# A change to a kernel

A Trainium2 kernel in raw Bass. Each change is traced through the code before it is run; then its result is given, and at the end why.

## The inputs

From the reference program:

~~~python
D_MODEL = 2048
BATCH = 1
SEQ = 256
DEPTH = 1
HEAD_DIM = 128
N_HEADS = D_MODEL // HEAD_DIM
H_A = N_HEADS // 2
H_B = N_HEADS - H_A
D_A = H_A * HEAD_DIM
D_B = H_B * HEAD_DIM
D_PROJ = 3 * D_A + 3 * D_B + H_B
DILATED_PATTERNS = ((128, 1), (512, 4), (2048, 16))
NUM_BUCKETS = 32
MAX_DISTANCE = 2048
FOX_BLOCK = 128
D_FF = ((8 * D_MODEL // 3 + 127) // 128) * 128
RMS_EPS = 1e-6
NEG_INF = -1e30
ATTN_SCALE = HEAD_DIM ** -0.5
kernel_name = "hybrid_dilated_fox_macaron"
_drawn_inputs = setup_inputs
def setup_inputs(seed: int = 0) -> dict:
    key = jax.random.key(seed)
    ks = jax.random.split(key, 17)
    f32 = jnp.float32
    def gain(k, shape):
        return (1.0 + 0.02 * jax.random.normal(k, shape)).astype(f32)
    x = jax.random.normal(ks[0], (BATCH, SEQ, D_MODEL), f32)
    ffn1_norm = gain(ks[1], (DEPTH, D_MODEL))
    ffn1_w_in = jax.random.normal(ks[2], (DEPTH, D_MODEL, 2 * D_FF), f32) * D_MODEL ** -0.5
    ffn1_w_out = jax.random.normal(ks[3], (DEPTH, D_FF, D_MODEL), f32) * D_FF ** -0.5
    mix_norm = gain(ks[4], (DEPTH, D_MODEL))
    w_in = jax.random.normal(ks[5], (DEPTH, D_MODEL, D_PROJ), f32) * D_MODEL ** -0.5
    q_norm_a = gain(ks[6], (DEPTH, HEAD_DIM))
    k_norm_a = gain(ks[7], (DEPTH, HEAD_DIM))
    q_norm_b = gain(ks[8], (DEPTH, HEAD_DIM))
    k_norm_b = gain(ks[9], (DEPTH, HEAD_DIM))
    forget_bias = (jnp.linspace(1.0, 4.0, H_B, dtype=f32)[None, :]
                   + 0.1 * jax.random.normal(ks[10], (DEPTH, H_B), f32))
    rel_bias_table = 0.5 * jax.random.normal(ks[11], (NUM_BUCKETS, H_A), f32)
    w_out = jax.random.normal(ks[12], (DEPTH, D_A + D_B, D_MODEL), f32) * (D_A + D_B) ** -0.5
    ffn2_norm = gain(ks[13], (DEPTH, D_MODEL))
    ffn2_w_in = jax.random.normal(ks[14], (DEPTH, D_MODEL, 2 * D_FF), f32) * D_MODEL ** -0.5
    ffn2_w_out = jax.random.normal(ks[15], (DEPTH, D_FF, D_MODEL), f32) * D_FF ** -0.5
    return {"x": x, "ffn1_norm": ffn1_norm, "ffn1_w_in": ffn1_w_in, "ffn1_w_out": ffn1_w_out,
            "mix_norm": mix_norm, "w_in": w_in, "q_norm_a": q_norm_a, "k_norm_a": k_norm_a,
            "q_norm_b": q_norm_b, "k_norm_b": k_norm_b, "forget_bias": forget_bias,
            "rel_bias_table": rel_bias_table, "w_out": w_out, "ffn2_norm": ffn2_norm,
            "ffn2_w_in": ffn2_w_in, "ffn2_w_out": ffn2_w_out}
def setup_inputs(seed=0):
    import zlib
    import numpy as np
    out = dict(_drawn_inputs(seed))
    spreads = {}
    factors = {'ffn1_norm': 6.069,
     'mix_norm': 6.224,
     'q_norm_a': 8.0,
     'k_norm_a': 8.0,
     'q_norm_b': 8.0,
     'k_norm_b': 8.0,
     'ffn2_norm': 7.337}
    for name, (base, spread) in spreads.items():
        noise = np.random.default_rng([zlib.crc32(name.encode()), seed]).standard_normal(out[name].shape)
        drawn = base * np.exp(spread * noise) if base else spread * noise
        out[name] = __import__('jax').numpy.asarray(drawn.astype(out[name].dtype))
    for name, factor in factors.items():
        out[name] = (out[name] * factor).astype(out[name].dtype)
    return out
~~~

## The kernel

This version passes the check below. Parts that the changes do not touch are left out, as marked.

~~~python
import math
from contextlib import ExitStack
import numpy as np
import concourse.bass as bass
from concourse import mybir
P = 128
D_MODEL, SEQ, HEAD_DIM = 2048, 256, 128
D_FF = ((8 * D_MODEL // 3 + 127) // 128) * 128
KT = D_MODEL // P
FT = D_FF // P
TB = SEQ // P
H_A = H_B = 8
N_HEADS = H_A + H_B
D_A = H_A * HEAD_DIM
EPS = 1e-6
SCALE = HEAD_DIM ** -0.5
MASKED = -1e30
NUM_BUCKETS, MAX_DISTANCE = 32, 2048
PATTERNS = ((128, 1), (512, 4), (2048, 16))
VEC = 384
HALF = KT // 2
OUT_TILES = [min(KT, FT - KT * t) for t in range(3)]
RAW_SLOTS, HALF_SLOTS = 3, 4
UNROLL = 6
FFN_IN = [0, 0]
FFN_OUT = [0, 0]
FFN_OUT[0] = 2 * FT
HEADS = FFN_OUT[0] + 3 * KT
W_OUT = HEADS + 3 * N_HEADS
FFN_IN[1] = W_OUT + KT
FFN_OUT[1] = FFN_IN[1] + 2 * FT
END = FFN_OUT[1] + 3 * KT
B_FFN_IN, B_FFN_OUT = [0, 0], [0, 0]
B_FFN_OUT[0] = 2 * FT
B_HEADS = B_FFN_OUT[0] + KT
B_W_OUT = B_HEADS + 3 * N_HEADS
# ... lines 37 to 39 left out
    def __init__(self, off, reg=None, step=0):
        self.off, self.reg, self.step = off, reg, step
    def __add__(self, k):
        return Count(self.off + k, self.reg, self.step)
    def __sub__(self, k):
        return self + (-k)
    def __mul__(self, k):
        return Count(self.off * k, self.reg, self.step * k)
    def __floordiv__(self, k):
        assert self.step % k == 0
        return Count(self.off // k, self.reg, self.step // k)
    def __mod__(self, k):
        assert self.step % k == 0
        return self.off % k
    def exists(self):
        return self.off >= 0
    def value(self):
        return self.off if self.reg is None or not self.step else self.reg * self.step + self.off
def wait(eng, sem, count):
    if isinstance(count, int):
        count = Count(count)
    assert count.reg is None or count.off >= 0
    if count.reg is None and count.off <= 0:
        return
    eng.wait_ge(sem, count.value())
def cols(index, size):
    return bass.ds((index * size).value(), size)
def layer(nc, io, out):
    f32, f32r = mybir.dt.float32, mybir.dt.float32r
    ALU, ACT, AX = mybir.AluOpType, mybir.ActivationFunctionType, mybir.AxisListType
    ctx = ExitStack()
    with ctx:
        base = -(-nc.sbuf_base // 64) * 64
        place = [base]
        def sb(name, shape, dtype=f32):
            size = -(-int(np.prod(shape[1:])) * 4 // 32) * 32
            t = nc.alloc_sbuf_tensor_at(name, shape, dtype, offset=place[0])
            place[0] += size
            return t
# ... lines 79 to 81 left out
        raw = sb("raw", [P, RAW_SLOTS, KT, P])
        whi = sb("whi", [P, HALF_SLOTS, HALF, P], f32r)
        wlo = sb("wlo", [P, HALF_SLOTS, HALF, P], f32r)
        main = sb("main", [P, 2, SEQ])
        total = sb("total", [P, 2, SEQ])
# ... lines 87 to 142 left out
        def ps(name):
            return ctx.enter_context(nc.psum_tensor(name, [P, 512], f32))
# ... lines 145 to 149 left out
        scratch = nc.dram_tensor("bias_vectors", (H_A, P, VEC), f32).ap()
        def sem(name):
            return ctx.enter_context(nc.semaphore(name))
        raw_full = [sem(f"raw_full{s}") for s in range(RAW_SLOTS)]
        weights_hi, weights_lo, weights_used = sem("weights_hi"), sem("weights_lo"), sem("weights_used")
        main_copied, block_summed = sem("main_copied"), sem("block_summed")
        gate_scaled, silu_done, up_scaled, act_done, act_hi, act_ready = (
# ... lines 157 to 179 left out
        vN_psum, vN_ready, logit_psum, logit_ready, max_ready, nmax_ready, exp_ready = (
            sem(n) for n in ("vN_psum", "vN_ready", "logit_psum", "logit_ready", "max_ready", "nmax_ready", "exp_ready"))
        den_ready, rden_ready, prob_ready, probT_psum, probT_ready, o_psum, mix_hi, mix_ready = (
            sem(n) for n in ("den_ready", "rden_ready", "prob_ready", "probT_psum", "probT_ready", "o_psum", "mix_hi", "mix_ready"))
        ost_psum, ost_ready = sem("ost_psum"), sem("ost_ready")
        stored = [sem("stored0"), sem("stored1")]
        def x_tile(j):
            return xT[:, cols(j, SEQ)]
        def x_split(j, part):
            return xs[:, bass.ds(j.value(), 1), part, :].rearrange("p a s -> p (a s)")
        def d_tile(head, lo, hi):
            at = (head // 2 + (H_A if head % 2 else 0)) * (3 * P)
            return dmat[:, bass.ds((at + lo).value(), hi - lo)]
        def mix_tile(head, part):
            at = head // 2 + (H_A if head % 2 else 0)
            return mix[:, bass.ds(at.value(), 1), part, :].rearrange("p a s -> p (a s)")
        def half_tiles(h_in_block):
            t, half = h_in_block // 2, h_in_block % 2
            return min(HALF, OUT_TILES[t] - HALF * half)
        block = ctx.enter_context(nc.Block())
        @block.sync
        def _(sp):
            def piece(n, src, tiles=KT):
                wait(sp, weights_lo, (n - RAW_SLOTS + 1) * 2)
                sp.dma_start(raw[:, n % RAW_SLOTS, 0:tiles, :], src).then_inc(raw_full[n % RAW_SLOTS], 16)
            sp.dma_start(gain_rows[:], io["ffn1_norm"][0].rearrange("(k p) -> k p", p=P)).then_inc(gains_loaded, 16)
            x_rows = io["x"][0].rearrange("(b p) d -> p b d", p=P)
# ... lines 207 to 212 left out
                def in_piece(q, n):
                    c = (q // 2) * P + (D_FF if q % 2 else 0)
                    piece(n, w_in[:, :, bass.ds(c.value(), P)])
# ... lines 216 to 238 left out
        def _(pool):
# ... lines 240 to 255 left out
            def add_square(X, j0):
                wait(pool, x_squared, X + 1)
                if j0:
                    wait(pool, xms_psum, X.off // KT)
                    pool.tensor_copy(ssq[:], xsq[:, X % 2, :]).then_inc(ssq_added, 1)
                else:
                    wait(pool, ssq_added, X)
                    pool.tensor_tensor(ssq[:], ssq[:], xsq[:, X % 2, :], ALU.add).then_inc(ssq_added, 1)
            def x_power(s):
                wait(pool, xms_ready, s + 1)
                pool.tensor_tensor(xrs[:], xms[:], neg_half[:], ALU.pow).then_inc(xrs_ready, 1)
# ... lines 267 to 270 left out
            for s in (1, 2):
                first = KT * (s - 1)
                add_square(Count(first), True)
                add_square(Count(first + 1), False)
                with pool.Fori(0, KT // 2 - 1) as i:
                    for j in range(2):
                        add_square(Count(first + 2 + j, i, 2), False)
                if s == 1:
                    pool.wait_ge(weights_used, 2 * HEADS)
                    pool.wait_ge(vec_stored, 16)
                    pool.dma_start(mult[:], io["c_mult"]).then_inc(mixer_loaded, 16)
# ... lines 282 to 290 left out
        def _(pe):
            mm = nc.tensor.matmul
            def pair(bank, slot, kk, moving, first, last, m=P):
                mm(bank[:, 0:2 * SEQ], whi[:, slot, kk, :], moving.rearrange("p a s -> p (a s)"), start=first, stop=False,
                   skip_group_check=True)
                return mm(bank[:, SEQ:2 * SEQ], wlo[:, slot, kk, :], moving[:, 0, :], start=False, stop=last,
                          skip_group_check=True)
            def half(h, bank, tiles, k0, k_total, moving, before=None):
                wait(pe, weights_lo, h + 1)
                for kk in range(tiles):
                    k = k0 + kk
                    if before:
                        before(k)
                    last = pair(bank, h % HALF_SLOTS, kk, moving[:, k, :, :], k == 0, k == k_total - 1)
                last.then_inc(weights_used, 1)
            def in_block(n, b, moving, before=None, between=None):
                wait(pe, block_summed, b - 1)
                half(n * 2, acc[b % 2], HALF, 0, KT, moving, before)
                if between:
                    between()
                half(n * 2 + 1, acc[b % 2], HALF, HALF, KT, moving, before)
            def out_block(n, b, before=None):
                wait(pe, block_summed, b - 1)
                for h in range(6):
                    half(n * 2 + h, acc[b % 2], half_tiles(h), HALF * h, FT, act, before)
            def x_stats(s):
                wait(pe, ssq_added, KT * s)
                for b in range(TB):
                    last = mm(ps_st[:, b:b + 1], ssq[:, b * P:(b + 1) * P], inv_d[:], start=True, stop=True)
                last.then_inc(xms_psum, 1)
            def x_spread(s):
                wait(pe, xrs_ready, s + 1)
                for b in range(TB):
                    last = mm(ps_bc[:, b * P:(b + 1) * P], xrs[:, b:b + 1].to_broadcast([P, P]), ident[:],
                              start=True, stop=True, skip_group_check=True)
                last.then_inc(rstd_psum, 1)
            pe.wait_ge(gains_loaded, 16)
# ... lines 328 to 336 left out
            def small_products():
                pe.wait_ge(gains2_loaded, 6 * 16)
                pe.wait_ge(gains_ready, 1)
                rows = 2 * KT + 4
                nc.tensor.transpose(ps_st[:, 0:rows], gain_rows2[:], ident[0:rows, 0:rows]).then_inc(gains_psum, 1)
                pe.wait_ge(vec_loaded, 48)
                mm(ps_o[0:H_A, 0:VEC], table[:], one_hot[:], start=True, stop=True).then_inc(vec_psum, 1)
            def ffn_in(u, before, s):
                n, b = FFN_IN[u], B_FFN_IN[u]
                in_block(Count(n), Count(b), xs, before)
                if u:
                    x_stats(s)
                in_block(Count(n + 1), Count(b + 1), xs, between=lambda: x_spread(s))
                with pe.Fori(0, (2 * FT - 2) // UNROLL) as i:
                    for q in range(2, 2 + UNROLL):
                        in_block(Count(n + q, i, UNROLL), Count(b + q, i, UNROLL), xs)
            def tile_ready(first):
                return lambda k: wait(pe, x_ready, first + k + 1)
            small_products()
            ffn_in(0, tile_ready(0), 0)
# ... lines 357 to 361 left out
            def head_stats(H):
                if not H.exists():
                    return
                wait(pe, squared_ready, H * 2 + 2)
                mm(ps_st[:], inv_hr[:].to_broadcast([P, P]), hsq_hi[:, H % 2, :], start=True, stop=False)
                mm(ps_st[:], inv_hr[:].to_broadcast([P, P]), hsq_lo[:, H % 2, :], start=False, stop=True).then_inc(hms_psum, 1)
            def v_turn(H):
                if not H.exists():
                    return
                wait(pe, v_ready, H + 1)
                wait(pe, vN_ready, H)
                for b in range(TB):
                    last = nc.tensor.transpose(ps_v[:, b * P:(b + 1) * P], vT[:, b * P:(b + 1) * P], ident[:])
                last.then_inc(vN_psum, 1)
            def logits(H):
                if not H.exists():
                    return
                wait(pe, qn_ready, H + 1)
                wait(pe, kn_ready, H + 1)
                mm(ps_l[:, 0:P], qn[:, 0:P], kn[:, 0:P], start=True, stop=True, skip_group_check=True)
                mm(ps_l[:, P:3 * P], qn[:, P:2 * P], kn[:], start=True, stop=True,
                   skip_group_check=True).then_inc(logit_psum, 1)
            def prob_turn(H):
                if not H.exists():
                    return
                wait(pe, prob_ready, H + 1)
                for c in range(3):
                    last = nc.tensor.transpose(ps_pt[:, c * P:(c + 1) * P], pnorm[:, c * P:(c + 1) * P], ident[:])
                last.then_inc(probT_psum, 1)
            def weighted(H):
                if not H.exists():
                    return
                wait(pe, probT_ready, H + 1)
                wait(pe, vN_ready, H + 1)
                wait(pe, mix_ready, H)
                mm(ps_o[:, 0:SEQ], vN[:, H % 2, 0, :], probT[:, 0:SEQ], start=True, stop=False, skip_group_check=True)
                mm(ps_o[:, P:SEQ], vN[:, H % 2, 1, :], probT[:, SEQ:3 * P], start=False, stop=True,
                   skip_group_check=True).then_inc(o_psum, 1)
            def forget_product():
                pe.wait_ge(wf_ready, 1)
                for k in range(KT):
                    mm(ps_l[0:H_B, 0:2 * SEQ], wf_hi[:, k, :], xs[:, k, :, :].rearrange("p a s -> p (a s)"),
                       start=k == 0, stop=False, skip_group_check=True)
                    last = mm(ps_l[0:H_B, SEQ:2 * SEQ], wf_lo[:, k, :], xs[:, k, 0, :], start=False, stop=k == KT - 1,
                              skip_group_check=True)
                last.then_inc(f_psum, 1)
            def forget_turn():
                pe.wait_ge(nlf_ready, 1)
                for b in range(TB):
                    last = nc.tensor.transpose(ps_v[:, b * H_B:(b + 1) * H_B], f_tot[:, b * P:(b + 1) * P], ident[0:H_B, 0:H_B])
                last.then_inc(nlfT_psum, 1)
            def forget_sums():
                pe.wait_ge(nlfT_ready, 1)
                pe.wait_ge(mixer_loaded, 5 * 16)
                mm(ps_st[:, 0:H_B], upper[:, 0, 0:P], nlfT[:, 0, :], start=True, stop=True, skip_group_check=True)
                mm(ps_st[:, H_B:2 * H_B], upper[:, 0, P:SEQ], nlfT[:, 0, :], start=True, stop=False, skip_group_check=True)
                mm(ps_st[:, H_B:2 * H_B], upper[:, 1, P:SEQ], nlfT[:, 1, :], start=False, stop=True,
                   skip_group_check=True).then_inc(ncum_psum, 1)
                for h in range(H_B):
                    bank = row_banks[h % 2]
                    wait(pe, d_built, h - 1)
                    mm(bank[:, 0:SEQ], nlfT[:, 0, h:h + 1].to_broadcast([P, P]), upper[:, 0, :], start=True, stop=False,
                       skip_group_check=True)
                    mm(bank[:, P:SEQ], nlfT[:, 1, h:h + 1].to_broadcast([P, P]), upper[:, 1, P:SEQ], start=False, stop=True,
                       skip_group_check=True).then_inc(row_psum, 1)
            def head(n, b, H, before=None, forget=False):
                def stats_at(k):
                    if before:
                        before(k)
                    if k == 2:
                        head_stats(H - 1)
                in_block(n, b, xs, stats_at)
                if forget:
                    x_stats(1)
                    forget_product()
                    x_spread(1)
                in_block(n + 1, b + 1, xs)
                if forget:
                    forget_turn()
                v_turn(H - 1)
                prob_turn(H - 2)
                in_block(n + 2, b + 2, xs)
                if forget:
                    forget_sums()
                logits(H - 1)
                weighted(H - 2)
            for H in range(4):
                head(Count(HEADS + 3 * H), Count(B_HEADS + 3 * H), Count(H), tile_ready(KT) if H == 0 else None, H == 0)
            with pe.Fori(0, N_HEADS // 2 - 2) as i:
                for g in range(2):
                    head(Count(HEADS + 12 + 3 * g, i, 6), Count(B_HEADS + 12 + 3 * g, i, 6), Count(4 + g, i, 2))
            last_head = N_HEADS - 1
            def part(j, tiles, first=False):
                h0 = 2 * (W_OUT + j)
                for k in tiles:
                    if first and k == tiles[0]:
                        wait(pe, block_summed, B_W_OUT + j - 1)
                        wait(pe, weights_lo, h0 + 2)
                    done = pair(acc[(B_W_OUT + j) % 2], (h0 + k // HALF) % HALF_SLOTS, k % HALF, mix[:, k, :, :],
                                first and k == tiles[0], k == KT - 1)
                    if k in (HALF - 1, KT - 1):
                        done.then_inc(weights_used, 1)
            pe.wait_ge(mix_ready, last_head - 3)
            part(0, [0, 1], True)
            head_stats(Count(last_head))
            part(0, [2, 3, 4, 5, 8, 9, 10, 11, 12, 13])
            pe.wait_ge(mix_ready, last_head - 1)
            part(0, [6, 14])
            v_turn(Count(last_head))
            prob_turn(Count(last_head - 1))
            part(1, [0, 1, 2, 3, 4, 5, 6], True)
            weighted(Count(last_head - 1))
            part(1, [8, 9, 10])
            logits(Count(last_head))
            part(1, [11, 12, 13, 14])
            prob_turn(Count(last_head))
            weighted(Count(last_head))
            pe.wait_ge(mix_ready, last_head + 1)
            part(0, [7, 15])
            part(1, [7, 15])
            for j in range(2, 4):
                in_block(Count(W_OUT + j), Count(B_W_OUT + j), mix)
            with pe.Fori(0, (KT - 4) // UNROLL) as i:
                for q in range(4, 4 + UNROLL):
                    in_block(Count(W_OUT + q, i, UNROLL), Count(B_W_OUT + q, i, UNROLL), mix)
            def out_turn(j):
                wait(pe, x_updated, j + 3 * KT + 1)
                wait(pe, ost_ready, j - 1)
                for b in range(TB):
                    last = nc.tensor.transpose(o_banks[j % 2][:, b * P:(b + 1) * P],
                                               x_final[:, j % 2, b * P:(b + 1) * P], ident[:])
                last.then_inc(ost_psum, 1)
            ffn_in(1, tile_ready(2 * KT), 2)
            out_block(Count(FFN_OUT[1]), Count(B_FFN_OUT[1]), lambda k: wait(pe, act_ready, FT + k + 1))
            out_block(Count(FFN_OUT[1] + 3), Count(B_FFN_OUT[1] + 1))
            out_turn(Count(0))
            with pe.Fori(0, KT // 2 - 1) as i:
                for j in range(2):
                    out_block(Count(FFN_OUT[1] + 6 + 3 * j, i, 6), Count(B_FFN_OUT[1] + 2 + j, i, 2))
                    out_turn(Count(1 + j, i, 2))
            out_turn(Count(KT - 1))
        @block.scalar
        def _(act_e):
            A = nc.scalar.activation
            def split(h, tiles=HALF):
                n = h // 2
                slot, first = n % RAW_SLOTS, HALF * (h % 2)
                wait(act_e, raw_full[slot], (n // RAW_SLOTS + 1) * 16)
                wait(act_e, weights_used, h - HALF_SLOTS + 1)
                A(whi[:, h % HALF_SLOTS, 0:tiles, :], raw[:, slot, first:first + tiles, :], ACT.Copy).then_inc(weights_hi, 1)
            def copy_main(b, used):
                wait(act_e, weights_used, used)
                A(main[:, b % 2, :], acc[b % 2][:, 0:SEQ], ACT.Copy).then_inc(main_copied, 1)
            def x_split_hi(X, j):
                wait(act_e, x_updated, X + 1)
                A(x_split(j, 0), x_tile(j), ACT.Copy, scale=gains[:, bass.ds(X.value(), 1)]).then_inc(x_hi, 1)
            def x_square_free(X):
                wait(act_e, ssq_added, X - (KT + 1))
            def x_square(X, j):
                A(xsq[:, X % 2, :], x_tile(j), ACT.Square).then_inc(x_squared, 1)
            def copy_rstd(s):
                wait(act_e, rstd_psum, s + 1)
                A(rstd[:], ps_bc[:, 0:SEQ], ACT.Copy).then_inc(rstd_ready, 1)
            act_e.wait_ge(small_set, 2)
            A(xss4[:, 0, 0:1], inv_h[:], ACT.Square).then_inc(table_warm, 1)
            act_e.wait_ge(table_warm, 1)
            act_e.wait_ge(gains_ready, 1)
            for j in range(KT):
                x_split_hi(Count(j), Count(j))
                if j in (6, 11):
                    split(Count(j // 7))
                if j >= KT // 2:
                    c, b = (j - KT // 2) // TB, j % TB
                    w = D_MODEL // 4
                    act_e.wait_ge(x_loaded[c], 16)
                    A(x_in_sq[:, c, b, :], x_in[:, b, c * w:(c + 1) * w], ACT.Square, accum_out=xss4[:, b, c:c + 1]).then_inc(xss4_ready, 1)
            split(Count(2))
            split(Count(3))
            act_e.wait_ge(f_loaded, 32)
            A(wf_hi[:], wf[:], ACT.Copy).then_inc(wf_hi_ready, 1)
            A(inv_hr[:], inv_h[:], ACT.Copy).then_inc(inv_hr_ready, 1)
            def hidden_early(u, p):
                copy_main(p + B_FFN_IN[u], (p + FFN_IN[u] + 1) * 2)
            def hidden_late(u, p, is_up):
                F = p // 2 + u * FT
                if is_up:
                    wait(act_e, act_done, F + 1)
                    A(act[:, bass.ds((p // 2).value(), 1), 0, :].rearrange("p a s -> p (a s)"), act_f[:], ACT.Copy).then_inc(act_hi, 1)
                else:
                    wait(act_e, gate_scaled, F + 1)
                    A(silu[:], gate[:], ACT.Silu).then_inc(silu_done, 1)
            def out_late(u, j):
                if u == 0:
                    x_square_free(j + KT)
                    x_split_hi(j + KT, j)
                    x_square(j + KT, j)
                else:
                    store(j - 1)
            def store(j):
                if not j.exists():
                    return
                wait(act_e, ost_psum, j + 1)
                wait(act_e, stored[j % 2], (j // 2) * 16)
                A(ost[:, j % 2, :, :], o_banks[j % 2][:, 0:SEQ].rearrange("p (b d) -> p b d", b=TB), ACT.Copy).then_inc(ost_ready, 1)
                wait(act_e, ost_ready, j + 1)
                act_e.dma_start(out[0].rearrange("(b p) d -> p b d", p=P)[:, :, cols(j, P)], ost[:, j % 2, :, :]).then_inc(stored[j % 2], 16)
            def swiglu(u):
                copy_rstd(2 * u)
                with act_e.Fori(0, (2 * FT - 2) // UNROLL) as i:
                    for q in range(2, 2 + UNROLL):
# ... lines 572 to 587 left out
                        out_late(u, Count(0))
                with act_e.Fori(0, KT // 2 - 1) as i:
                    for q in range(UNROLL, 2 * UNROLL):
                        n = Count(FFN_OUT[u] + q, i, UNROLL)
                        j = Count((q - 4) // 3, i, 2)
                        split(n * 2, half_tiles(q % 3 * 2))
                        if q % 3 == 1:
                            copy_main(j + B_FFN_OUT[u], (j * 3 + (FFN_OUT[u] + 3)) * 2)
                        split(n * 2 + 1, half_tiles(q % 3 * 2 + 1))
                        if q % 3 == 1:
                            out_late(u, j)
            def last_out(u):
                copy_main(Count(B_FFN_OUT[u] + KT - 1), Count(FFN_OUT[u] + 3 * KT) * 2)
            swiglu(0)
            def exps(H):
                if not H.exists():
                    return
                wait(act_e, nmax_ready, H + 1)
                for b in range(TB):
                    c = slice(b * P, b * P + (b + 1) * P)
                    last = A(prob[:, c], prob[:, c], ACT.Exp, bias=nmx[:, b:b + 1],
                             **({"accum_out": den[:, b:b + 1]} if H % 2 else {}))
                last.then_inc(exp_ready, 1)
            def copy_vN(H):
                if H.exists():
                    wait(act_e, vN_psum, H + 1)
                    A(vN[:, H % 2, :, :], ps_v[:, 0:SEQ].rearrange("p (b d) -> p b d", b=TB), ACT.Copy).then_inc(vN_ready, 1)
            def copy_probT(H):
                if H.exists():
                    wait(act_e, probT_psum, H + 1)
                    A(probT[:], ps_pt[:, 0:3 * P], ACT.Copy).then_inc(probT_ready, 1)
            def mix_split_hi(H):
                if H.exists():
                    wait(act_e, o_psum, H + 1)
                    A(mix_tile(H, 0), ps_o[:, 0:SEQ], ACT.Copy).then_inc(mix_hi, 1)
            def head_rstd(H):
                if H.exists():
                    wait(act_e, hms_ready, H + 1)
                    A(hrs[:], hms[:], ACT.Ln, scale=-2.0).then_inc(hlog_ready, 1)
                    wait(act_e, hlog_ready, H + 1)
                    A(hrs[:], hrs[:], ACT.Exp, scale=-0.5).then_inc(hrs_guessed, 1)
            def square_hi(H, c):
                wait(act_e, squared, H * 2 + (c + 1))
                A(hsq_hi[:, H % 2, c * SEQ:(c + 1) * SEQ], hsq[:, c, :], ACT.Copy).then_inc(squared_hi, 1)
            def head_slots(H, forget=False):
                n, b = H * 3 + (HEADS + 2), H * 3 + B_HEADS
                used = H * 6 + 2 * (HEADS + 1)
                split(n * 2)
                copy_main(b, used)
                if forget:
                    wait(act_e, f_psum, 1)
                    A(f_main, ps_l[0:H_B, 0:SEQ], ACT.Copy).then_inc(f_copied, 1)
                    copy_rstd(1)
                head_rstd(H - 1)
                split(n * 2 + 1)
                square_hi(H, 0)
                if forget:
                    wait(act_e, f_step, 4)
                    A(f_exp, f_main, ACT.Exp).then_inc(f_exped, 1)
                    wait(act_e, f_exped, 1)
                    A(f_exp, f_exp, ACT.Ln, bias=1.0).then_inc(f_exped, 1)
                split((n + 1) * 2)
                copy_main(b + 1, used + 2)
                if forget:
                    wait(act_e, nlfT_psum, 1)
                    A(nlfT[:], ps_v[:, 0:TB * H_B].rearrange("p (b h) -> p b h", b=TB), ACT.Copy).then_inc(nlfT_ready, 1)
                copy_vN(H - 1)
                copy_probT(H - 2)
                split((n + 1) * 2 + 1)
                square_hi(H, 1)
                split((n + 2) * 2)
                copy_main(b + 2, used + 4)
                mix_split_hi(H - 2)
                split((n + 2) * 2 + 1)
                exps(H - 1)
            split(Count(2 * HEADS))
            split(Count(2 * HEADS + 1))
            split(Count(2 * HEADS + 2))
            last_out(0)
            split(Count(2 * HEADS + 3))
            out_late(0, Count(KT - 1))
            for H in range(4):
                head_slots(Count(H), H == 0)
            with act_e.Fori(0, N_HEADS // 2 - 2) as i:
                for g in range(2):
                    head_slots(Count(4 + g, i, 2))
            last_head = N_HEADS - 1
            head_rstd(Count(last_head))
            copy_vN(Count(last_head))
            copy_probT(Count(last_head - 1))
            exps(Count(last_head))
            mix_split_hi(Count(last_head - 1))
            copy_probT(Count(last_head))
            mix_split_hi(Count(last_head))
            def mixed_slot(n, j):
                split(n * 2)
                copy_main(j + B_W_OUT, (j + (W_OUT + 1)) * 2)
                split(n * 2 + 1)
                x_square_free(j + 2 * KT)
                x_split_hi(j + 2 * KT, j)
                x_square(j + 2 * KT, j)
            for j in range(2):
                mixed_slot(Count(W_OUT + 2 + j), Count(j))
            with act_e.Fori(0, (KT - 4) // UNROLL) as i:
                for q in range(UNROLL):
                    mixed_slot(Count(W_OUT + 4 + q, i, UNROLL), Count(2 + q, i, UNROLL))
            for j in range(2):
                mixed_slot(Count(FFN_IN[1] + j), Count(KT - 2 + j))
            swiglu(1)
            last_out(1)
            store(Count(KT - 2))
            store(Count(KT - 1))
            for s in range(2):
                act_e.wait_ge(stored[s], 16 * KT // 2)
        @block.vector
        def _(dve):
            V = nc.vector
            def split(h, tiles=HALF):
                n = h // 2
                slot, first = n % RAW_SLOTS, HALF * (h % 2)
                wait(dve, weights_hi, h + 1)
                V.tensor_tensor(wlo[:, h % HALF_SLOTS, 0:tiles, :], raw[:, slot, first:first + tiles, :],
                                whi[:, h % HALF_SLOTS, 0:tiles, :].bitcast(f32), ALU.subtract).then_inc(weights_lo, 1)
            def add_halves(b):
                wait(dve, main_copied, b + 1)
                V.tensor_tensor(total[:, b % 2, :], main[:, b % 2, :], acc[b % 2][:, SEQ:2 * SEQ], ALU.add).then_inc(block_summed, 1)
            def scaled(b, dest, done):
                wait(dve, block_summed, b + 1)
                V.tensor_tensor(dest, total[:, b % 2, :], rstd[:], ALU.mult).then_inc(done, 1)
            def x_split_lo(X, j):
                wait(dve, x_hi, X + 1)
                wait(dve, x_updated, X + 1)
                V.scalar_tensor_tensor(x_split(j, 1), x_tile(j), gains[:, bass.ds(X.value(), 1)],
                                       x_split(j, 0).bitcast(f32), ALU.mult, ALU.subtract).then_inc(x_ready, 1)
            def x_mean_square(s):
                wait(dve, xms_psum, s)
                V.tensor_scalar(xms[:], ps_st[:, 0:TB], EPS, None, ALU.add).then_inc(xms_ready, 1)
            dve.wait_ge(gains_psum, 1)
            V.tensor_copy(gains[:, 0:KT], ps_st[:, 0:KT]).then_inc(gains_ready, 1)
            dve.wait_ge(gains_ready, 1)
            for j in range(KT + 1):
                if j < KT:
                    dve.wait_ge(x_psum, j + 1)
                    V.tensor_copy(x_tile(Count(j)), x_banks[j % 4][:, 0:SEQ]).then_inc(x_updated, 1)
                if j > 0:
                    x_split_lo(Count(j - 1), Count(j - 1))
                if j in (7, 12):
                    split(Count(j // 8))
            dve.wait_ge(xss4_ready, 8)
            V.reduce_sum(xss[:], xss4[:], AX.X).then_inc(xss_ready, 1)
            dve.wait_ge(xss_ready, 1)
            V.tensor_scalar(xms[:], xss[:], 1.0 / D_MODEL, EPS, ALU.mult, ALU.add).then_inc(xms_ready, 1)
            split(Count(2))
            split(Count(3))
            dve.wait_ge(gains_psum, 2)
            V.tensor_copy(gains[:, KT:3 * KT + 4], ps_st[:, 0:2 * KT + 4]).then_inc(gains_ready, 1)
            dve.wait_ge(gains_ready, 2)
            for g in range(2):
                q = 3 * KT + 2 * g
                V.scalar_tensor_tensor(gqk[:, g:g + 1], gains[:, q:q + 1], SCALE, gains[:, q + 1:q + 2],
                                       ALU.mult, ALU.mult).then_inc(gqk_ready, 1)
            dve.wait_ge(vec_psum, 1)
            V.tensor_tensor(vec[:], ps_o[0:H_A, 0:VEC], vec_mask[:], ALU.add).then_inc(vec_ready, 1)
            dve.wait_ge(wf_hi_ready, 1)
            V.tensor_tensor(wf_lo[:], wf[:], wf_hi[:].bitcast(f32), ALU.subtract).then_inc(wf_ready, 1)
            def hidden_early(u, p, is_up):
                b, F = p + B_FFN_IN[u], p // 2 + u * FT
                add_halves(b)
                if is_up:
                    scaled(b, up[:], up_scaled)
                    wait(dve, up_scaled, F + 1)
                    wait(dve, silu_done, F + 1)
                    V.tensor_tensor(act_f[:], silu[:], up[:], ALU.mult).then_inc(act_done, 1)
                else:
                    wait(dve, rstd_ready, 2 * u + 1)
                    scaled(b, gate[:], gate_scaled)
            def hidden_late(u, p, is_up):
                if not is_up:
                    return
                F, f = p // 2 + u * FT, p // 2
                wait(dve, act_done, F + 1)
                wait(dve, act_hi, F + 1)
                hi = act[:, bass.ds(f.value(), 1), 0, :].rearrange("p a s -> p (a s)")
                lo = act[:, bass.ds(f.value(), 1), 1, :].rearrange("p a s -> p (a s)")
                V.tensor_tensor(lo, act_f[:], hi.bitcast(f32), ALU.subtract).then_inc(act_ready, 1)
            def add_to_x(b, j, factor, dest=None):
                wait(dve, block_summed, b + 1)
                V.scalar_tensor_tensor(x_tile(j) if dest is None else dest, total[:, b % 2, :], factor, x_tile(j),
                                       ALU.mult, ALU.add).then_inc(x_updated, 1)
            def out_early(u, j):
                b = j + B_FFN_OUT[u]
                add_halves(b)
                add_to_x(b, j, 0.5, x_final[:, j % 2, :] if u else None)
            def out_late(u, j):
                if u == 0:
                    x_split_lo(j + KT, j)
# ... lines 784 to 816 left out
            def square(H, c, source):
                wait(dve, q_ready if c == 0 else k_ready, H + 1)
                V.tensor_tensor(hsq[:, c, :], source, source, ALU.mult).then_inc(squared, 1)
            def square_lo(H, c):
                wait(dve, squared_hi, H * 2 + (c + 1))
                V.tensor_tensor(hsq_lo[:, H % 2, c * SEQ:(c + 1) * SEQ], hsq[:, c, :],
                                hsq_hi[:, H % 2, c * SEQ:(c + 1) * SEQ].bitcast(f32), ALU.subtract).then_inc(squared_ready, 1)
            def head_mean_square(H):
                if H.exists():
                    wait(dve, hms_psum, H + 1)
                    V.tensor_scalar(hms[:], ps_st[:], EPS, -0.5, ALU.add, ALU.mult).then_inc(hms_ready, 1)
            def correct_head_rstd(H):
                if not H.exists():
                    return
                wait(dve, hrs_guessed, H + 1)
                V.tensor_tensor(hcorr[:], hrs[:], hrs[:], ALU.mult).then_inc(hcorr_step, 1)
                wait(dve, hcorr_step, H * 2 + 1)
                V.tensor_tensor(hcorr[:], hcorr[:], hms[:], ALU.mult).then_inc(hcorr_step, 1)
                wait(dve, hcorr_step, H * 2 + 2)
                V.scalar_tensor_tensor(hrs[:], hcorr[:], 1.5, hrs[:], ALU.add, ALU.mult).then_inc(hrs_ready, 1)
            def norm_qk(H):
                if H.exists():
                    wait(dve, hrs_ready, H + 1)
                    V.tensor_tensor(qn[:], qT[:, H % 2, :], hrs[:, 0:SEQ], ALU.mult).then_inc(qn_ready, 1)
                    V.scalar_tensor_tensor(kn[:], kT[:], gqk[:, H % 2:H % 2 + 1], hrs[:, SEQ:2 * SEQ],
                                           ALU.mult, ALU.mult).then_inc(kn_ready, 1)
            def softmax_max(H):
                if not H.exists():
                    return
                wait(dve, logit_psum, H + 1)
                V.tensor_tensor(prob[:], ps_l[:, 0:3 * P], d_tile(H, 0, 3 * P), ALU.add).then_inc(logit_ready, 1)
                wait(dve, logit_ready, H + 1)
                for b in range(TB):
                    last = V.reduce_max(mx[:, b:b + 1], prob[:, b * P:b * P + (b + 1) * P], AX.X)
                last.then_inc(max_ready, 1)
                wait(dve, max_ready, H + 1)
                V.tensor_scalar(nmx[:], mx[:], -1.0, None, ALU.mult).then_inc(nmax_ready, 1)
            def softmax_norm(H):
                if not H.exists():
                    return
                wait(dve, exp_ready, H + 1)
                if H % 2 == 0:
                    for b in range(TB):
                        c = slice(b * P, b * P + (b + 1) * P)
                        last = V.scalar_tensor_tensor(prob[:, c], prob[:, c], 1.0, mult[:, c], ALU.mult, ALU.mult,
                                                      accum_out=den[:, b:b + 1])
                    last.then_inc(den_ready, 1)
                    wait(dve, den_ready, H // 2 + 1)
                V.reciprocal(rden[:], den[:]).then_inc(rden_ready, 1)
                wait(dve, rden_ready, H + 1)
                for b in range(TB):
                    c = slice(b * P, b * P + (b + 1) * P)
                    last = V.tensor_scalar(pnorm[:, c], prob[:, c], rden[:, b:b + 1], None, ALU.mult)
                last.then_inc(prob_ready, 1)
            def mix_split_lo(H):
                if H.exists():
                    wait(dve, mix_hi, H + 1)
                    V.tensor_tensor(mix_tile(H, 1), ps_o[:, 0:SEQ], mix_tile(H, 0).bitcast(f32), ALU.subtract).then_inc(mix_ready, 1)
            def forget_gate():
                wait(dve, f_copied, 1)
                V.tensor_tensor(f_tot, f_main, ps_l[0:H_B, SEQ:2 * SEQ], ALU.add).then_inc(f_step, 1)
                wait(dve, f_step, 1)
                V.tensor_tensor(f_tot, f_tot, rstd[0:H_B, :], ALU.mult).then_inc(f_step, 1)
                wait(dve, f_step, 2)
                V.tensor_scalar(f_tot, f_tot, f_bias[:], None, ALU.add).then_inc(f_step, 1)
                wait(dve, f_step, 3)
                V.scalar_tensor_tensor(f_main, f_tot, -1.0, f_tot, ALU.mult, ALU.min).then_inc(f_step, 1)
                wait(dve, f_step, 4)
                V.tensor_scalar(f_tot, f_tot, -1.0, 0.0, ALU.mult, ALU.max).then_inc(f_step, 1)
            def forget_bias_tiles():
                wait(dve, ncum_psum, 1)
                V.tensor_copy(ncum[:], ps_st[:, 0:TB * H_B].rearrange("p (b h) -> p b h", b=TB)).then_inc(ncum_ready, 1)
                wait(dve, ncum_ready, 1)
                dve.wait_ge(mixer_loaded, 5 * 16)
                for h in range(H_B):
                    wait(dve, row_psum, h + 1)
                    for b in range(TB):
                        lo, hi = b * P, b * P + (b + 1) * P
                        last = V.scalar_tensor_tensor(d_tile(Count(2 * h + 1), lo, hi), row_banks[h % 2][:, 0:(b + 1) * P],
                                                      ncum[:, b, h:h + 1], causal[:, lo:hi], ALU.subtract, ALU.add)
                    last.then_inc(d_built, 1)
                wait(dve, d_built, H_B)
            def head_slots(H, forget=False):
                n, b = H * 3 + (HEADS + 2), H * 3 + B_HEADS
                split(n * 2)
                if forget:
                    x_mean_square(1)
                add_halves(b)
                if forget:
                    wait(dve, rstd_ready, 2)
                scaled(b, qT[:, H % 2, :], q_ready)
                square(H, 0, qT[:, H % 2, :])
                if forget:
                    forget_gate()
                correct_head_rstd(H - 1)
                norm_qk(H - 1)
                split(n * 2 + 1)
                if forget:
                    wait(dve, f_step, 5)
                    wait(dve, f_exped, 2)
                    V.tensor_tensor(f_tot, f_tot, f_exp, ALU.add).then_inc(nlf_ready, 1)
                square_lo(H, 0)
                split((n + 1) * 2)
                add_halves(b + 1)
                wait(dve, kn_ready, H)
                scaled(b + 1, kT[:], k_ready)
                square(H, 1, kT[:])
                split((n + 1) * 2 + 1)
                square_lo(H, 1)
                split((n + 2) * 2)
                add_halves(b + 2)
                scaled(b + 2, vT[:], v_ready)
                if forget:
                    forget_bias_tiles()
                softmax_max(H - 1)
                mix_split_lo(H - 2)
                split((n + 2) * 2 + 1)
                head_mean_square(H)
                softmax_norm(H - 1)
            split(Count(2 * HEADS))
            split(Count(2 * HEADS + 1))
            split(Count(2 * HEADS + 2))
            out_early(0, Count(KT - 1))
            split(Count(2 * HEADS + 3))
            out_late(0, Count(KT - 1))
            for H in range(4):
                head_slots(Count(H), H == 0)
            with dve.Fori(0, N_HEADS // 2 - 2) as i:
                for g in range(2):
                    head_slots(Count(4 + g, i, 2))
            last_head = N_HEADS - 1
            correct_head_rstd(Count(last_head))
            norm_qk(Count(last_head))
            softmax_max(Count(last_head))
            mix_split_lo(Count(last_head - 1))
            softmax_norm(Count(last_head))
            mix_split_lo(Count(last_head))
            def mixed_slot(n, j):
                b = j + B_W_OUT
                split(n * 2)
                add_halves(b)
                add_to_x(b, j, 1.0)
                split(n * 2 + 1)
                x_split_lo(j + 2 * KT, j)
            for j in range(2):
                mixed_slot(Count(W_OUT + 2 + j), Count(j))
            with dve.Fori(0, (KT - 4) // UNROLL) as i:
                for q in range(UNROLL):
                    mixed_slot(Count(W_OUT + 4 + q, i, UNROLL), Count(2 + q, i, UNROLL))
            for j in range(2):
                mixed_slot(Count(FFN_IN[1] + j), Count(KT - 2 + j))
            swiglu(1)
            out_early(1, Count(KT - 1))
def buckets():
    d = np.arange(SEQ, dtype=np.float32)
    exact = NUM_BUCKETS // 2
    large = exact + (np.log(np.maximum(d, np.float32(1)) / np.float32(exact)) / np.float32(math.log(MAX_DISTANCE / exact))
                     * np.float32(NUM_BUCKETS - exact)).astype(np.int32)
    return np.where(np.arange(SEQ) < exact, np.arange(SEQ), np.minimum(large, NUM_BUCKETS - 1))
def constants():
    dist = np.arange(SEQ)
    count = sum(((dist % d == 0) & (dist <= w)).astype(np.float32) for w, d in PATTERNS)
    one_hot = np.zeros((NUM_BUCKETS, VEC), np.float32)
    vec_mask = np.full((H_A, VEC), MASKED, np.float32)
    for d, bucket in enumerate(buckets()):
        if count[d]:
            one_hot[bucket, SEQ - 1 - d] = 1
            vec_mask[:, SEQ - 1 - d] = 0
    p = np.arange(P)[:, None]
    delta = np.concatenate([p - np.arange(P)[None], P + p - np.arange(SEQ)[None]], axis=1)
    c_mult = np.where(delta >= 0, count[np.maximum(delta, 0)], 0).astype(np.float32)
    c_causal = np.where(delta >= 0, 0, MASKED).astype(np.float32)
    j = np.arange(TB)[None, :, None] * P + np.arange(P)[:, None, None]
    c_upper = (j <= np.arange(SEQ)[None, None, :]).astype(np.float32)
    return {"c_one_hot": one_hot, "c_vec_mask": vec_mask, "c_mult": c_mult, "c_causal": c_causal, "c_upper": c_upper}
def kernel(**inputs):
    import concourse.bacc as bacc
    from concourse.bass_utils import run_bass_kernel_spmd
    nc = bacc.Bacc("TRN2", target_bir_lowering=False, num_devices=1)
    arrays = {name: np.ascontiguousarray(a) for name, a in {**inputs, **constants()}.items()}
    io = {name: nc.dram_tensor(name, a.shape, mybir.dt.from_np(a.dtype), kind="ExternalInput").ap() for name, a in arrays.items()}
    out = nc.dram_tensor("out", (1, SEQ, D_MODEL), mybir.dt.float32, kind="ExternalOutput").ap()
    layer(nc, io, out)
    result = run_bass_kernel_spmd(nc, [arrays], core_ids=[0])
    return result.results[0]["out"]
~~~

## The check

Each version is built for the chip and then run in the instruction-level simulator with its race detector on. The run must end, and the outputs must be finite and agree with the reference within bounds. A version can fail by a data race, a semaphore race, a deadlock, NaN or inf, wrong values, a read of memory that it has not written, or a refusal by the build. The simulator fills memory that was never written with NaN and refuses most reads of bytes that still belong to an earlier tile.

## Change 1, to the kernel above

~~~diff
--- before.py
+++ after.py
@@ -465,20 +465,23 @@
             part(0, [0, 1], True)
             head_stats(Count(last_head))
             part(0, [2, 3, 4, 5, 8, 9, 10, 11, 12, 13])
+            v_turn(Count(last_head))
             pe.wait_ge(mix_ready, last_head - 1)
             part(0, [6, 14])
-            v_turn(Count(last_head))
+            part(1, [0, 1, 2, 3, 4, 5, 6], True)
             prob_turn(Count(last_head - 1))
-            part(1, [0, 1, 2, 3, 4, 5, 6], True)
+            part(1, [8, 9])
             weighted(Count(last_head - 1))
-            part(1, [8, 9, 10])
             logits(Count(last_head))
-            part(1, [11, 12, 13, 14])
+            part(1, [10, 11, 12, 13, 14])
+            pe.wait_ge(mix_ready, last_head)
+            part(0, [7])
+            part(1, [7])
             prob_turn(Count(last_head))
             weighted(Count(last_head))
             pe.wait_ge(mix_ready, last_head + 1)
-            part(0, [7, 15])
-            part(1, [7, 15])
+            part(0, [15])
+            part(1, [15])
             for j in range(2, 4):
                 in_block(Count(W_OUT + j), Count(B_W_OUT + j), mix)
             with pe.Fori(0, (KT - 4) // UNROLL) as i:
@@ -675,8 +678,8 @@
             head_rstd(Count(last_head))
             copy_vN(Count(last_head))
             copy_probT(Count(last_head - 1))
+            mix_split_hi(Count(last_head - 1))
             exps(Count(last_head))
-            mix_split_hi(Count(last_head - 1))
             copy_probT(Count(last_head))
             mix_split_hi(Count(last_head))
             def mixed_slot(n, j):
@@ -947,8 +950,8 @@
             last_head = N_HEADS - 1
             correct_head_rstd(Count(last_head))
             norm_qk(Count(last_head))
+            mix_split_lo(Count(last_head - 1))
             softmax_max(Count(last_head))
-            mix_split_lo(Count(last_head - 1))
             softmax_norm(Count(last_head))
             mix_split_lo(Count(last_head))
             def mixed_slot(n, j):
~~~

### Trace

1. The diff, hunk by hunk.
 - PE tail: `v_turn(Count(last_head))` moves above the wait on `mix_ready` 14 (`ps_v`, `vN_psum`).
 - PE tail: the part(1) pieces are redistributed around `prob_turn(14)`, `weighted(14)` and `logits(15)` (`ps_pt`, `ps_o`, `ps_l`, `acc`).
 - PE tail: a wait on `mix_ready` 15 is added. `part(0, [7])` and `part(1, [7])` come before `prob_turn(15)`; `part(0, [15])` and `part(1, [15])` come last (`weights_used`, `whi`, `wlo`, `mix`).
 - ACT tail: `mix_split_hi(14)` goes before `exps(15)`.
 - DVE tail: `mix_split_lo(14)` goes before `softmax_max(15)`.

2. Constants. FT = 43, so FFN_OUT[0] = 86, HEADS = 134, W_OUT = 182, B_FFN_OUT[0] = 86, B_HEADS = 102, B_W_OUT = 150. For part(0), h0 = 364 and the bank is acc[0]; its halves 364 and 365 sit in slots 0 and 1. For part(1), h0 = 366, bank acc[1], slots 2 and 3.

3. Does the early `v_turn(15)` overwrite live `ps_v`? It waits `v_ready` 16 and `vN_ready` 15. The second comes after `copy_vN(14)` has read the bank. Then `copy_vN(15)` writes vN slot 1, last read by `weighted(13)`; that product precedes `v_turn(15)` on PE, and the Trainium skill's TensorE page says matmuls complete in program order. Closed.

4. Are the mix tiles ready? `mix_tile` places head 12 at k=6, head 13 at k=14, head 14 at k=7 and head 15 at k=15. The waits are 14 before k=6 and 14, 15 before k=7, and 16 before k=15. Every read is covered.

5. Can the new order hang? `prob_turn(14)` needs `prob_ready` 15, given by `softmax_norm(14)` inside `head_slots(15)`. ACT then copies probT(14), `weighted(14)` raises `o_psum` to 15, ACT splits hi and DVE splits lo, raising `mix_ready` to 15. `logits(15)` needs only `norm_qk(15)`, which stands before `mix_split_lo(14)` on DVE. `softmax_max(15)`, `exps(15)` and `softmax_norm(15)` follow, then `prob_turn(15)`. part(1) wants `weights_lo` 368; `head_slots(15)` splits up to half 367, which meets it. No cycle appears.

6. Are probT, pnorm and ps_o reused safely? `copy_probT(15)` waits `probT_psum` 16, after `weighted(14)` on PE. `softmax_norm(15)` follows `logit_psum` 16, which is after `prob_turn(14)`. `weighted(15)` waits `mix_ready` 15, which follows both readers of `ps_o`. These close.

7. What does `weights_used` mean now? `part` increments on `if k in (HALF - 1, KT - 1)`, that is k=7 and k=15. All earlier blocks leave 364. The old order gave 365 (half 364), 366 (half 365), 367 (half 366), 368 (half 367). The new order gives:
 - `part(0, [7])`: 365, half 364 done;
 - `part(1, [7])`: 366, half 366 done, half 365 not done;
 - `part(0, [15])`: 367, half 365 done;
 - `part(1, [15])`: 368.
 Value 366 no longer says that block 150 is complete.

8. Who waits for 366? ACT's first `mixed_slot(Count(184), Count(0))` runs `split(368)`, waiting `weights_used` 365, then `copy_main(150, (0 + 183) * 2)`, waiting 366, then reads `acc[0][:, 0:SEQ]`. PE still has to issue `part(0, [15])`, whose `pair` writes `acc[0][:, 0:512]`.

9. Could something else order them? ACT arrives after `mix_split_hi(15)`, hence after `o_psum` 16; PE had already issued both k=7 products. PE's k=15 products wait for `mix_ready` 16 from DVE's `mix_split_lo(15)`. ACT does not wait for that. `split(368)` also waits raw_full[1], whose piece 184 waits only `weights_lo` 364. Nothing makes `copy_main` follow `part(0, [15])`. ACT reads acc[0] while TensorE may write it: the same bank and quadrants, unordered. The PSUM page of the Trainium skill names this a collision, and the partial sum could be copied without head 15.

10. Is the weight slot hit as well? `split(369)` waits 369 - 3 = 366 and writes `whi` slot 1, where `part(0, [15])` still reads half 365. DVE's `split(369)` then writes `wlo` slot 1 after `weights_hi` 370. A second unordered pair. For block 151, `copy_main` waits 368, after both halves, so it is sound.

11. Is it a semaphore race instead? All `weights_used` increments come from PE in order, so 366 has one definite producer; it is just the wrong one. Wrong values could follow, but the unordered accesses come first for a race detector. The left-out lines (swiglu, bank declarations) do not change this. The forecast is a data race between `copy_main(150)` and `part(0, [15])` on acc[0], with `whi` slot 1 behind it.

Verdict before the run: it fails with a data race (chance of passing: 3 in 100).

### Result

The version failed with a data race.

~~~text
RaceCondition: Single-core race (core 0)
READ(whi_52) without proper synchronization with prior op WRITE(whi_52) which is Activation instruction #816, but this READ is only synchronized with Activation instructions through #813.
Prior Instruction I-4281 : ACT Activation wait:S[weights_used]>=366 out=[dt.float32r@whi_52_set+1024:[[4096, 128], [1, 1024]]] in=[dt.float32@raw_51_set+3072:[[6144, 128], [1, 1024]], 0, 1, 0] func=ActivationFunctionType.Copy  update:S[weights_hi]++1
Current Instruction I-2392 :  PE Matmult wait:S[mix_ready]>=16 out=[dt.float32@acc0_set:[[512, 128], [1, 512]]] in=[dt.float32r@mix_87_set+7680:[[8192, 128], [1, 512]], dt.float32r@whi_52_set+1920:[[4096, 128], [1, 128]]] start_tensor_calc=False stop_tensor_calc=False tile_size=(128, 128) tile_position=(0, 0) 
~~~

## Trying a fix

Step 10 found this pair. Instruction I-4281 is ACT's `split(369)`, waiting 366 and writing `whi` at +1024, slot 1. I-2392 is `part(0, [15])`, reading +1920, tile 7 of that slot. This repair makes increment 366 follow half 365, so the k=7 product of part(1) has to come later.

~~~diff
--- before.py
+++ after.py
@@ -477,10 +477,9 @@
             pe.wait_ge(mix_ready, last_head)
             part(0, [7])
-            part(1, [7])
             prob_turn(Count(last_head))
             weighted(Count(last_head))
             pe.wait_ge(mix_ready, last_head + 1)
             part(0, [15])
-            part(1, [15])
+            part(1, [7, 15])
             for j in range(2, 4):
                 in_block(Count(W_OUT + j), Count(B_W_OUT + j), mix)
~~~

The increments 365 to 368 again release halves 364, 365, 366 and 367 in that order. This covers `split(368)` to `split(371)`, `copy_main(150)` at 366 and `copy_main(151)` at 368. Each bank still takes k=15 last, and no wait is added. The early `v_turn` and the reordered head 14 work stay. The remaining risk is a hidden second fault there, such as a bank shared through a left-out declaration; steps 3 to 6 found none. Chance of passing: 93 in 100.

The patched version passed the check.

The pass confirms that 366 now follows `part(0, [15])` and that the rest of the change holds in the simulator; the patched version was not run on a chip. It cures the fault and gives up the issue of `part(1, [7])` before `prob_turn(15)`. The fix's "has to come later" is too strong: it is enough to move the increment, not the product. No other printed place shows the slip.

## Why change 1 failed

The deciding rule is the code's counting convention: `weights_used` is a bare count, and each waiter takes a value to mean that all halves up to a given one are finished, so the increment that reaches a value must come after every half that the value is taken to cover. Before the change `part(0, [7, 15])` preceded `part(1, [7, 15])`, which kept that order. A chip has no other ordering here: weights could be overwritten, and `copy_main(150)` could read `acc[0]` during a TensorE write, a collision by the PSUM page of the Trainium skill.

The trace in hindsight. The forecast of a data race was right. Steps 7 and 10 decided it, and both hold: the first lists which half each count releases, the second names the reported pair. Step 11 put `copy_main(150)` on `acc[0]` first with `whi` behind it; the message names only `whi`, so the `acc[0]` pair and the `wlo` slot 1 pair follow from the code but were not reported. In the patched version the order of the increments closes all three. Its pass also supports steps 3 to 6: the early `v_turn` and the reordered mix splits brought no hang or race in the simulator.

To carry over. When a change interleaves two consumers that share one counting semaphore, write down which buffer each count value frees in the new issue order and compare it with what every waiter on that value overwrites or reads.
